# A change to a kernel

A Trainium2 kernel in Tile. Each change is traced through the code before it is run; then its result is given, and at the end why.

## The inputs

From the reference program:

~~~python
D_MODEL = 1024
BATCH = 1
SEQ = 256
DEPTH = 1
CHUNK = 64
Q_BLOCK = 2 * CHUNK
HEAD_DIM = 64
CONV_CH = 256
CONV_W = 3
SB_HEADS = 6
FOX_HEADS = 6
SB_DIM = SB_HEADS * HEAD_DIM
FOX_DIM = FOX_HEADS * HEAD_DIM
D_MIX = CONV_CH + SB_DIM + FOX_DIM
D_IN = 3 * CONV_CH + 3 * SB_DIM + 3 * FOX_DIM + FOX_HEADS
N_MOD = 6
N_EXPERTS = 32
TOP_K = 4
D_EXPERT = D_MODEL
SWIGLU_ALPHA = 1.702
SWIGLU_LIMIT = 7.0
EPS = 1e-6
kernel_name = 'hybrid_conv_stickbreak_fox_moe_adaln'
_drawn_inputs = setup_inputs
def setup_inputs(seed: int = 0) -> dict:
    key = jax.random.key(seed)
    ks = jax.random.split(key, 24)
    nrm = jax.random.normal
    f32 = jnp.float32
    L, D, E = DEPTH, D_MODEL, N_EXPERTS
    return {
        'x': nrm(ks[0], (BATCH, SEQ, D), f32),
        'c': nrm(ks[1], (BATCH, D), f32),
        'norm1_g': 1.0 + 0.05 * nrm(ks[2], (L, D), f32),
        'w_ada': 0.5 * D ** -0.5 * nrm(ks[3], (L, D, N_MOD * D), f32),
        'b_ada': 0.02 * nrm(ks[4], (L, N_MOD * D), f32),
        'w_in': D ** -0.5 * nrm(ks[5], (L, D, D_IN), f32),
        'conv_w': CONV_W ** -0.5 * nrm(ks[6], (L, CONV_W, CONV_CH), f32),
        'sb_q_g': 1.0 + 0.05 * nrm(ks[7], (L, HEAD_DIM), f32),
        'sb_k_g': 1.0 + 0.05 * nrm(ks[8], (L, HEAD_DIM), f32),
        'fox_q_g': 1.0 + 0.05 * nrm(ks[9], (L, HEAD_DIM), f32),
        'fox_k_g': 1.0 + 0.05 * nrm(ks[10], (L, HEAD_DIM), f32),
        'fox_f_b': 2.0 + 0.5 * nrm(ks[11], (L, FOX_HEADS), f32),
        'out_norm_g': 1.0 + 0.05 * nrm(ks[12], (L, D_MIX), f32),
        'w_out': D_MIX ** -0.5 * nrm(ks[13], (L, D_MIX, D), f32),
        'norm2_g': 1.0 + 0.05 * nrm(ks[14], (L, D), f32),
        'router_w': D ** -0.5 * nrm(ks[15], (L, D, E), f32),
        'router_b': 0.01 * nrm(ks[16], (L, E), f32),
        'w_mlp1': D ** -0.5 * nrm(ks[17], (L, E, D, 2 * D_EXPERT), f32),
        'b_mlp1': 0.01 * nrm(ks[18], (L, E, 2 * D_EXPERT), f32),
        'w_mlp2': D_EXPERT ** -0.5 * nrm(ks[19], (L, E, D_EXPERT, D), f32),
        'b_mlp2': 0.01 * nrm(ks[20], (L, E, D), f32),
    }
def setup_inputs(seed=0):
    import zlib
    import numpy as np
    out = dict(_drawn_inputs(seed))
    spreads = {}
    factors = {'sb_q_g': 5.896,
     'sb_k_g': 6.644,
     'fox_q_g': 6.262,
     'fox_k_g': 5.046,
     'router_b': 3.484,
     'b_mlp1': 28.214,
     'b_mlp2': 34.867}
    for name, (base, spread) in spreads.items():
        noise = np.random.default_rng([zlib.crc32(name.encode()), seed]).standard_normal(out[name].shape)
        drawn = base * np.exp(spread * noise) if base else spread * noise
        out[name] = __import__('jax').numpy.asarray(drawn.astype(out[name].dtype))
    for name, factor in factors.items():
        out[name] = (out[name] * factor).astype(out[name].dtype)
    return out
~~~

## The kernel

This version passes the check below.

~~~python
import itertools
from contextlib import ExitStack, contextmanager, nullcontext
import concourse.bass as bass
import concourse.tile as tile
from concourse import mybir
from concourse.masks import make_identity
from concourse._compat import with_exitstack
F32 = mybir.dt.float32
F32R = mybir.dt.float32r
BF16 = mybir.dt.bfloat16
I32 = mybir.dt.int32
U32 = mybir.dt.uint32
AF = mybir.ActivationFunctionType
ALU = mybir.AluOpType
AX = mybir.AxisListType
PSUM = bass.MemoryType.PSUM
P = 128
D = 1024
KD = D // P
S = 256
NT = S // P
NE = 32
TOPK = 4
HD = 64
EPS = 1e-6
BIG = -1.0e30
CH = 2048
KINDS = {"l": 7, "h": 8, "x": 2, "c": 3}
RING = "llllccchhhhhhxhhlllx"
CAP = 64
MORE = ((64, 32), (96, 64), (160, 64), (224, 32))
C_C, C_N1, C_N2, C_ON, C_CW, C_G = 0, 8, 16, 24, 32, 38
C_FB, C_RB, C_BC = 42, 48, 80
NP1 = 128
def bcast(ap, n):
    return ap.rearrange("p (a o) -> p a o", o=1).to_broadcast([ap.shape[0], ap.shape[1], n])
@with_exitstack
def trunk(ctx: ExitStack, tc: tile.TileContext, x_d, p1_d, p2_d, be_d, ada_d, win_d, wout_d, w1_d, w2_d, out_d):
    nc = tc.nc
    const = ctx.enter_context(tc.tile_pool(name="const", bufs=1))
    ring = ctx.enter_context(tc.tile_pool(name="ring", bufs=2))
    tmp = ctx.enter_context(tc.tile_pool(name="tmp", bufs=2))
    sm = ctx.enter_context(tc.tile_pool(name="sm", bufs=2))
    psA = ctx.enter_context(tc.tile_pool(name="psA", bufs=2, space=PSUM))
    psB = ctx.enter_context(tc.tile_pool(name="psB", bufs=2, space=PSUM))
    def big(kind, name):
        return ring.tile([P, CH], F32, tag=kind, bufs=KINDS[kind], name=name)
    def t2k(name, dtype=F32):
        return tmp.tile([P, 512], dtype, tag="t2", name=name)
    def t4o(name):
        return tmp.tile([P, 1024], F32, tag="o", bufs=1, name=name)
    def t1k(name, tag="aT"):
        return sm.tile([P, 256], F32, tag=tag, name=name)
    def pa(name):
        return psA.tile([P, 2, 512], F32, tag="A", name=name)
    def pj(name):
        return psB.tile([P, 512], F32, tag="J", name=name)
    def pb(name):
        return psB.tile([P, 512], F32, tag="B", name=name)
    last = []
    def mm(out, lhsT, rhs, start, stop):
        last[:] = [nc.tensor.matmul(out, lhsT, rhs, start=start, stop=stop, skip_group_check=True).ins]
    def turn(out, in_):
        last[:] = [nc.tensor.transpose(out, in_, ident).ins]
    def queue(*stages):
        for stage in stages:
            with tc.issue_after(last[0]) if last else nullcontext():
                stage()
    def mm3(out, lhsT, rhs, start, stop):
        for i, j in ((0, 0), (0, 1), (1, 0)):
            mm(out, lhsT[i].bitcast(F32R), rhs[j].bitcast(F32R), start and i + j == 0, stop and i == 1)
    def load(src, name, p=P, kind="l"):
        t = big(kind, name)[0:p, 0:src.shape[1]]
        nc.sync.dma_start(t, src)
        return t
    def split(t, name):
        hi, lo = big("h", f"{name}h"), big("h", f"{name}l")
        for i in range(2):
            cs = slice(i * CH // 2, (i + 1) * CH // 2)
            nc.scalar.copy(hi[:, cs].bitcast(F32R), t[:, cs])
            nc.vector.tensor_tensor(lo[:, cs].bitcast(F32R), t[:, cs], hi[:, cs], op=ALU.subtract)
        return hi, lo
    def view(pair, pattern, **kw):
        return tuple(t.rearrange(pattern, **kw) for t in pair)
    nc.scalar.preload_act_table_set("natural_log_exp_and_others")
    p1 = sm.tile([P, NP1], F32, tag="ox", name="p1")
    nc.scalar.dma_start(p1, p1_d)
    xr = const.tile([P, NT, D], F32, name="xr")
    nc.sync.dma_start(xr, x_d.rearrange("(t p) d -> p t d", p=P))
    fw, rw = t1k("fw"), t1k("rw")
    ident = const.tile([P, P], F32, name="ident")
    make_identity(nc, ident)
    one = const.tile([P, 1], F32, name="one")
    nc.vector.memset(one, 1.0)
    masks = big("c", "masks").rearrange("p (n c) -> p n c", c=P)
    nones, LT, NGE, zero, BD = (masks[:, i, :] for i in range(5))
    ONGT = masks[:, 5:7, :]
    NSB = masks[:, 7:10, :]
    NFX = masks[:, 10:13, :]
    ones = ONGT[:, 0, :]
    nc.vector.memset(ones, 1.0)
    nc.vector.memset(nones, -1.0)
    nc.vector.memset(zero, 0.0)
    def keep(out, src, fill, sign, op):
        nc.gpsimd.affine_select(out=out, in_=src, compare_op=op, fill=fill, base=0,
                                pattern=[[-sign, P]], channel_multiplier=sign)
    LE = sm.tile([P, P], F32, tag="ox", name="LE")
    keep(LE, ones, 0.0, -1, ALU.is_ge)
    keep(LT, ones, 0.0, -1, ALU.is_gt)
    keep(NGE, nones, 0.0, 1, ALU.is_ge)
    keep(ONGT[:, 1, :], ones, 0.0, 1, ALU.is_gt)
    GT = ONGT[:, 1, :]
    for t, sign, op in ((NSB, -1, ALU.is_gt), (NFX, 1, ALU.is_ge)):
        nc.vector.memset(t[:, 1, :], 0.0)
        for b in (0, 2):
            keep(t[:, b, :], zero, BIG, sign, op)
    nc.vector.memset(BD, 0.0)
    nc.vector.memset(BD[0:64, 0:64], 1.0)
    nc.vector.memset(BD[64:128, 64:128], 1.0)
    SELE = const.tile([P, NE], F32, name="SELE")
    for j in range(4):
        r = slice(32 * j, 32 * j + 32)
        nc.vector.tensor_copy(SELE[r, :], ident[r, r])
    SEL6 = SELE[:, 0:6]
    slots = const.tile([P, CAP + 32], F32, name="slots")
    iote = const.tile([P, NE], F32, name="iote")
    for t, base in ((slots, 1), (iote, 0)):
        n = t.shape[1]
        ints = t2k(f"iota{base}", I32)[:, 0:n]
        nc.gpsimd.iota(ints, pattern=[[1, n]], base=base, channel_multiplier=0)
        nc.vector.tensor_copy(t, ints)
    epsc = const.tile([P, 1], F32, name="epsc")
    nc.vector.memset(epsc, EPS)
    def rsqrt_mean(out, in_, n):
        nc.scalar.activation(out, in_, AF.Ln, scale=1.0 / n, bias=epsc)
        nc.scalar.activation(out, out, AF.Exp, scale=-0.5)
    hT2 = tuple(big("c", f"hT{i}").rearrange("p (k s) -> p k s", k=KD) for i in "hl")
    xn = big("x", "xn").rearrange("p (t d) -> p t d", t=NT)
    hT = big("x", "hT").rearrange("p (k s) -> p k s", k=KD)
    qkSB = big("x", "qkSB")
    v = big("x", "v").rearrange("p (t n) -> p t n", t=NT)
    ada, win, wout = {}, {}, {}
    order = "a0 a4 w0 a1 w6 a5 a2 a6 a3 a7 p0 w1 w7 p1 w2 w3 a8 a12 w4 a9 a16 w5 a10 a13 w8 a11 a17 w9 a14 a18 w10 a20 a15 w11 a19 a21 a22 a23 o1 o2 o3"
    for name in order.split():
        kind, c = name[0], int(name[1:])
        if kind == "p":
            nc.sync.dma_start((fw, rw)[c], p2_d[c])
        else:
            tiles, src = {"a": (ada, ada_d), "w": (win, win_d), "o": (wout, wout_d)}[kind]
            tiles[c] = load(src[c], name)
    be = const.tile([P, 768], F32, name="be")
    nc.sync.dma_start(be, be_d)
    silu = const.tile([P, KD], F32, name="silu")
    nc.scalar.activation(silu, p1[:, C_C:C_C + KD], AF.Exp, scale=-1.0)
    nc.vector.tensor_scalar(silu, silu, 1.0, None, op0=ALU.add)
    nc.vector.reciprocal(silu, silu)
    nc.vector.tensor_mul(silu, silu, p1[:, C_C:C_C + KD])
    silu_row = t4o("silurow")
    ps = pa("silurow").rearrange("p b n -> p (b n)")
    for k in range(KD):
        mm(ps[:, k * P:(k + 1) * P], silu[:, k:k + 1].to_broadcast([P, P]), ident, True, True)
    nc.scalar.copy(silu_row[:, 0:512], ps[:, 0:512])
    nc.vector.tensor_copy(silu_row[:, 512:D], ps[:, 512:D])
    mods = const.tile([P, 6, KD], F32, name="mods")
    bada = p1[:, C_BC:C_BC + 48].rearrange("p (m k) -> p m k", m=6)
    def mod(m, c):
        w = ada[4 * m + c].rearrange("p (i k) -> p i k", i=2)
        for i in range(2):
            k = 2 * c + i
            nc.vector.scalar_tensor_tensor(w[:, i], w[:, i], 1.0, silu_row, op0=ALU.mult, op1=ALU.mult,
                                           accum_out=mods[:, m, k:k + 1])
    def biased(m, n, c):
        cs = slice(2 * c, 2 * c + 2)
        nc.vector.tensor_tensor(mods[:, m:m + n, cs], mods[:, m:m + n, cs], bada[:, m:m + n, cs], op=ALU.add)
    def shift_scale(m, c, gain):
        biased(m, 2, c)
        cs = slice(2 * c, 2 * c + 2)
        nc.vector.scalar_tensor_tensor(mods[:, m + 1, cs], mods[:, m + 1, cs], 1.0, p1[:, gain + 2 * c:gain + 2 * c + 2],
                                       op0=ALU.add, op1=ALU.mult)
    def on_rows(ps, m, c):
        for i in range(2):
            mm(ps[:, i * P:(i + 1) * P], mods[:, m, 2 * c + i:2 * c + i + 1].to_broadcast([P, P]), ident, True, True)
    xn2 = const.tile([P, NT, D], F32, name="xn2")
    scratch = itertools.cycle((xn2[:, 0, :], xn2[:, 1, :]))
    for t in range(NT):
        ss = sm.tile([P, 1], F32, tag="ss", name=f"n1ss{t}")
        nc.scalar.activation(xn2[:, t, :], xr[:, t, :], AF.Square, accum_out=ss)
        rsqrt_mean(ss, ss, D)
        nc.vector.tensor_scalar(xn[:, t, :], xr[:, t, :], ss, None, op0=ALU.mult)
    t1, s1 = mods[:, 0, :], mods[:, 1, :]
    turned1 = {}
    def turn1(c):
        turned1[c] = pb(f"hTps{c}").rearrange("p (k s) -> p k s", k=2)
        for i in range(2):
            for t in range(NT):
                k = 2 * c + i
                turn(turned1[c][:, i, t * P:(t + 1) * P], xn[:, t, k * P:(k + 1) * P])
    def ada1(c):
        for m in range(2):
            mod(m, c)
        shift_scale(0, c, C_N1)
    def modulated1(c):
        for i in range(2):
            k = 2 * c + i
            tr = turned1[c][:, i, :]
            nc.vector.tensor_scalar(hT[:, k, :], tr, s1[:, k:k + 1], t1[:, k:k + 1], op0=ALU.mult, op1=ALU.add)
            nc.scalar.copy(hT2[0][:, k, :].bitcast(F32R), hT[:, k, :])
            nc.vector.tensor_tensor(hT2[1][:, k, :].bitcast(F32R), hT[:, k, :], hT2[0][:, k, :], op=ALU.subtract)
    gains = const.tile([P, 4], F32, name="gains")
    nc.vector.tensor_copy(gains, p1[:, C_G:C_G + 4])
    for j in (0, 2):
        nc.vector.tensor_scalar(gains[:, j:j + 1], p1[:, C_G + j:C_G + j + 1], HD ** -0.5, None, op0=ALU.mult)
    class Proj:
        def __init__(self, c, ps=None):
            self.c, self.ps = c, pj(f"pr{c}") if ps is None else ps
            self.w = view(split(win[c], f"win{c}"), "p (k n) -> p k n", k=KD)
            self.k = 0
        def steps(self, n=KD):
            a, b = (hT2, self.w) if 6 <= self.c <= 8 else (self.w, hT2)
            for k in range(self.k, self.k + n):
                for j in range(2):
                    mm3(self.ps[:, j * S:(j + 1) * S], [x[:, k, j * P:(j + 1) * P] for x in a], [x[:, k, :] for x in b],
                        k == 0 and j == 0, k == KD - 1)
            self.k += n
            return self.ps
    def proj(c):
        return Proj(c).steps()
    def v_cols(ps, c):
        at = (c - 6) * S
        nc.scalar.copy(v[:, :, at:at + S], ps.rearrange("p (t n) -> p t n", t=NT))
    def qk_norm(ps, i):
        sq = t2k(f"qksq{i}")
        nc.scalar.activation(sq, ps, AF.Square)
        ps2 = pb(f"qkss{i}")
        mm(ps2, BD, sq, True, True)
        rsqrt_mean(sq, ps2, HD)
        mixer, pair = i // 3, i % 3
        for j in range(2):
            nc.vector.scalar_tensor_tensor(qk[mixer][:, 2 * pair + j, :], ps[:, j * S:(j + 1) * S],
                                           gains[:, 2 * mixer + j:2 * mixer + j + 1],
                                           sq[:, j * S:(j + 1) * S], op0=ALU.mult, op1=ALU.mult)
    def two(t):
        return t[:, 0:768].rearrange("p (h s) -> p h s", h=2), t[:, 1024:1792].rearrange("p (h s) -> p h s", h=2)
    def sb_scores(pair):
        q, k = qk[0][:, 2 * pair, :], qk[0][:, 2 * pair + 1, :]
        ps = pa(f"sb{pair}")
        for blk in range(2):
            for j in range(2):
                r = slice(64 * j, 64 * j + 64)
                if blk == 0:
                    mm(ps[:, j, 0:256], k[r, 0:P], q[r, :], True, False)
                else:
                    mm(ps[:, j, 256:384], k[r, P:S], q[r, P:S], False, True)
        z = ps[:, :, 0:384]
        e, r = two(big("h", f"sbt{pair}"))
        nc.scalar.activation(e, z, AF.Abs)
        nc.scalar.activation(e, e, AF.Exp, scale=-1.0)
        nc.scalar.activation(e, e, AF.Ln, bias=1.0)
        nc.vector.scalar_tensor_tensor(r, z, 0.0, e, op0=ALU.max, op1=ALU.add)
        for b in (0, 2):
            blk_ = r[:, :, b * P:(b + 1) * P]
            nc.vector.tensor_mul(blk_, blk_, LT.rearrange("p (o s) -> p o s", o=1).to_broadcast([P, 2, P]))
        return ps, e, r
    def sb_weights(ps, e, r):
        for j in range(2):
            mm(ps[:, j, 0:384], NGE, r[:, j, :], False, False)
            mm(ps[:, j, P:S], nones, r[:, j, 256:384], False, True)
        for j in range(2):
            nc.vector.tensor_tensor(e[:, j, :], ps[:, j, 0:384], NSB.rearrange("p b s -> p (b s)"), op=ALU.add)
        nc.scalar.activation(e, e, AF.Exp)
        return e
    def values(w, chunk):
        ps = pb(f"pv{chunk}")
        head = 2 * (chunk - 2)
        for t in range(NT):
            for j in range(2):
                o = ps[64 * j:64 * j + 64, 0:256] if t == 0 else ps[64 * j:64 * j + 64, P:S]
                rhs = w[:, j, 0:256] if t == 0 else w[:, j, 256:384]
                mm(o, v[:, t, (head + j) * HD:(head + j + 1) * HD], rhs, t == 0, t == 1)
        sq = next(scratch)
        nc.scalar.copy(sq[:, 512:512 + S], ps[:, 0:S])
        nc.scalar.activation(sq[:, 0:S], sq[:, 512:512 + S], AF.Square)
        return sq
    def head_norm(sq, chunk):
        ps = pb(f"hnps{chunk}")
        mm(ps[:, 0:S], BD, sq[:, 0:S], True, True)
        rsqrt_mean(sq[:, 256:256 + S], ps[:, 0:S], HD)
        nc.vector.scalar_tensor_tensor(yT[:, chunk, :], sq[:, 512:512 + S], p1[:, C_ON + chunk:C_ON + chunk + 1],
                                       sq[:, 256:256 + S], op0=ALU.mult, op1=ALU.mult)
    logf = const.tile([P, NT, 6], F32, name="logf")
    def forget_gate():
        ps = pb("flog")
        for h in range(2):
            for j in range(4):
                k = 2 * j + h
                mm(ps[32 * j:32 * j + 32, :S], fw[:, 32 * k:32 * k + 32], hT[:, k, :], h == 0, h == 1)
        part = sm.tile([P, 256], F32, tag="part", name="flogp")
        nc.scalar.copy(part, ps[:, :S])
        ps = pb("flogt")
        for t in range(NT):
            mm(ps[:, 8 * t:8 * t + 6], part[:, t * P:(t + 1) * P], SEL6, True, True)
        f = sm.tile([P, NT, 6], F32, tag="f", name="f")
        g = sm.tile([P, NT, 6], F32, tag="f", name="g")
        nc.vector.tensor_tensor(f, ps[:, 0:16].rearrange("p (t n) -> p t n", t=NT)[:, :, 0:6],
                                p1[:, C_FB:C_FB + 6].rearrange("p (o n) -> p o n", o=1).to_broadcast([P, NT, 6]),
                                op=ALU.add)
        nc.scalar.activation(g, f, AF.Abs)
        nc.scalar.activation(g, g, AF.Exp, scale=-1.0)
        nc.scalar.activation(g, g, AF.Ln, bias=1.0)
        nc.vector.scalar_tensor_tensor(logf, f, 0.0, g, op0=ALU.min, op1=ALU.subtract)
    def fox_scores(pair):
        q, k = qk[1][:, 2 * pair, :], qk[1][:, 2 * pair + 1, :]
        tt = big("h", f"fxt{pair}")
        fa = tt[:, 0:512].rearrange("p (j t s) -> p j t s", j=2, t=2)
        w = tt[:, 1024:1792].rearrange("p (h s) -> p h s", h=2)
        for j in range(2):
            for t in range(NT):
                nc.scalar.activation(fa[:, j, t, :], LE, AF.Copy, scale=logf[:, t, 2 * pair + j:2 * pair + j + 1])
        ps = pa(f"fx{pair}")
        for blk in range(2):
            for j in range(2):
                r = slice(64 * j, 64 * j + 64)
                if blk == 0:
                    mm(ps[:, j, 0:P], q[r, 0:P], k[r, 0:P], True, False)
                else:
                    mm(ps[:, j, P:384], q[r, P:S], k[r, :], False, False)
        for j in range(2):
            h = 2 * pair + j
            mm(ps[:, j, 0:P], fa[:, j, 0, :], GT, False, False)
            mm(ps[:, j, P:S], logf[:, 0, h:h + 1].to_broadcast([P, P]), GT, False, False)
            mm(ps[:, j, P:384], fa[:, j, 1, :], ONGT.rearrange("p b s -> p (b s)"), False, True)
        st = sm.tile([P, 2, 3, 2], F32, tag="st", name=f"st{pair}")
        for j in range(2):
            nc.vector.tensor_tensor(w[:, j, :], ps[:, j, 0:384], NFX.rearrange("p b s -> p (b s)"), op=ALU.add)
            for b, cols in ((0, slice(0, P)), (1, slice(P, 384))):
                nc.vector.tensor_reduce(st[:, j, 0, b:b + 1], w[:, j, cols], axis=AX.X, op=ALU.max)
            nc.vector.tensor_scalar(st[:, j, 0, :], st[:, j, 0, :], -1.0, None, op0=ALU.mult)
            for b, cols in ((0, slice(0, P)), (1, slice(P, 384))):
                nc.scalar.activation(w[:, j, cols], w[:, j, cols], AF.Exp, bias=st[:, j, 0, b:b + 1],
                                     accum_out=st[:, j, 1, b:b + 1])
            nc.vector.reciprocal(st[:, j, 2, :], st[:, j, 1, :])
            for b, cols in ((0, slice(0, P)), (1, slice(P, 384))):
                nc.scalar.activation(w[:, j, cols], w[:, j, cols], AF.Copy, scale=st[:, j, 2, b:b + 1])
        return tt, w
    def fox_weights(tt, w, pair):
        ps = pa(f"fxT{pair}")
        wT = tt[:, 0:768].rearrange("p (h s) -> p h s", h=2)
        for j in range(2):
            for b in range(3):
                turn(ps[:, j, b * P:(b + 1) * P], w[:, j, b * P:(b + 1) * P])
        nc.scalar.copy(wT, ps[:, :, 0:384])
        return wT
    def conv_taps(ps, b):
        tt = next(scratch)
        nc.scalar.copy(tt[:, 0:S], ps[:, 0:S])
        vp = tt[:, 256:256 + S + 2]
        nc.vector.memset(vp[:, 0:2], 0.0)
        nc.vector.tensor_mul(vp[:, 2:], tt[:, 0:S], ps[:, S:2 * S])
        cw = p1[:, C_CW + 3 * b:C_CW + 3 * b + 3]
        y = sm.tile([P, S], F32, tag="part", name=f"cy{b}")
        nc.vector.tensor_scalar(y, vp[:, 0:S], cw[:, 0:1], None, op0=ALU.mult)
        nc.vector.scalar_tensor_tensor(y, vp[:, 1:S + 1], cw[:, 1:2], y, op0=ALU.mult, op1=ALU.add)
        nc.vector.scalar_tensor_tensor(y, vp[:, 2:S + 2], cw[:, 2:3], y, op0=ALU.mult, op1=ALU.add)
        return y
    def conv_out(ps, y, b):
        sq = next(scratch)
        nc.vector.tensor_mul(sq[:, 512:512 + S], y, ps[:, b * S:(b + 1) * S])
        nc.scalar.activation(sq[:, 0:S], sq[:, 512:512 + S], AF.Square)
        return sq
    g1 = sm.tile([P, D], F32, tag="xg", bufs=1, name="g1")
    g2 = const.tile([P, 512], F32, name="g2")
    t2, s2 = mods[:, 3, :], mods[:, 4, :]
    def gate_row(m, c):
        ps = pb(f"row{m}{c}")[:, 0:256]
        on_rows(ps, m, c)
        if m == 2:
            nc.scalar.copy(g1[:, 256 * c:256 * c + 256], ps)
        else:
            r = slice(0, 64) if c < 2 else slice(64, 128)
            nc.scalar.copy(g2[r, 256 * (c % 2):256 * (c % 2) + 256], ps[r, :])
    def gate_cols(m, c):
        mod(m, c)
        biased(m, 1, c)
    ops = {}
    def out_proj(t, ks, first=False, last=False, ns=(0, 1)):
        if t not in ops:
            ops[t] = pa(f"op{t}")
        ps = ops[t]
        for i, k in enumerate(ks):
            for n in ns:
                mm(ps[:, n, :], yT[:, k, t * P:(t + 1) * P], wout[k // 2][:, k % 2 * D + n * 512:k % 2 * D + (n + 1) * 512],
                   first and i == 0, last and i == len(ks) - 1)
    two_ps = pa("pr17")
    early = {}
    def begin(c, ps=None):
        early[c] = Proj(c, ps)
    def steps(c, n=KD):
        early[c].steps(n - early[c].k)
    queue(lambda: turn1(0),
          lambda: ada1(0),
          lambda: begin(0),
          lambda: turn1(1),
          lambda: modulated1(0),
          lambda: ada1(1),
          lambda: modulated1(1),
          lambda: begin(6),
          lambda: steps(0, 4),
          lambda: turn1(2),
          lambda: ada1(2),
          lambda: turn1(3),
          lambda: steps(6, 4),
          lambda: modulated1(2),
          lambda: ada1(3),
          lambda: steps(0, 6),
          lambda: modulated1(3),
          lambda: steps(6, 6),
          lambda: begin(1, two_ps[:, 0, :]),
          lambda: steps(1, 6),
          lambda: steps(0),
          lambda: steps(6),
          lambda: steps(1),
          lambda: begin(7, two_ps[:, 1, :]),
          lambda: steps(7))
    qk = [t.rearrange("p (i s) -> p i s", s=S) for t in (qkSB, big("h", "qkFX"))]
    yT = big("h", "yT").rearrange("p (k s) -> p k s", k=KD)
    for t in (qk[1], yT):
        nc.vector.tensor_copy(t[:, 0, 0:1], one)
    forget_gate()
    qk_norm(early[0].ps, 0)
    v_cols(early[6].ps, 6)
    qk_norm(early[1].ps, 1)
    v_cols(early[7].ps, 7)
    wout[0] = load(wout_d[0], "o0", kind="x")
    a2 = proj(2)
    s0 = sb_scores(0)
    gate_cols(2, 0)
    mod(3, 0)
    a3 = proj(3)
    s1_ = sb_scores(1)
    qk_norm(a2, 2)
    gate_row(2, 0)
    gate_cols(2, 1)
    w0 = sb_weights(*s0)
    mod(4, 0)
    a4 = proj(4)
    qk_norm(a3, 3)
    d0 = values(w0, 2)
    gate_row(2, 1)
    gate_cols(2, 2)
    shift_scale(3, 0, C_N2)
    w1 = sb_weights(*s1_)
    s2_ = sb_scores(2)
    mod(3, 1)
    a5 = proj(5)
    head_norm(d0, 2)
    qk_norm(a4, 4)
    d1 = values(w1, 3)
    f0 = fox_scores(0)
    gate_row(2, 2)
    gate_cols(2, 3)
    w2 = sb_weights(*s2_)
    mod(4, 1)
    a8 = proj(8)
    head_norm(d1, 3)
    qk_norm(a5, 5)
    v_cols(a8, 8)
    d2 = values(w2, 4)
    gate_row(2, 3)
    shift_scale(3, 1, C_N2)
    f1 = fox_scores(1)
    x0 = fox_weights(*f0, 0)
    mod(3, 2)
    a9 = proj(9)
    head_norm(d2, 4)
    d3 = values(x0, 5)
    y0 = conv_taps(a9, 0)
    f2 = fox_scores(2)
    x1 = fox_weights(*f1, 1)
    mod(4, 2)
    gate_cols(5, 0)
    a10 = proj(10)
    head_norm(d3, 5)
    d4 = values(x1, 6)
    y1 = conv_taps(a10, 1)
    shift_scale(3, 2, C_N2)
    gate_cols(5, 1)
    x2 = fox_weights(*f2, 2)
    mod(3, 3)
    a11 = proj(11)
    head_norm(d4, 6)
    d5 = values(x2, 7)
    gate_cols(5, 2)
    d6 = conv_out(a11, y0, 0)
    mod(4, 3)
    out_proj(0, (2, 3), first=True)
    head_norm(d5, 7)
    head_norm(d6, 0)
    gate_cols(5, 3)
    d7 = conv_out(a11, y1, 1)
    out_proj(0, (4, 5))
    head_norm(d7, 1)
    shift_scale(3, 3, C_N2)
    out_proj(0, (6, 7, 0, 1), last=True)
    weight = const.tile([P, NT, NE], F32, name="gate")
    ss2 = const.tile([P, NT, 2], F32, name="ss2")
    def residual(t, n):
        cs = slice(512 * n, 512 * n + 512)
        y = t2k(f"n2j{t}{n}")
        nc.vector.tensor_mul(y, ops[t][:, n, :], g1[:, cs])
        nc.vector.tensor_add(xr[:, t, cs], xr[:, t, cs], y)
        nc.scalar.activation(y, xr[:, t, cs], AF.Square, accum_out=ss2[:, t, n:n + 1])
    rstd2 = const.tile([P, NT], F32, name="rstd2")
    def norm2(t):
        r = rstd2[:, t:t + 1]
        nc.vector.tensor_add(r, ss2[:, t, 0:1], ss2[:, t, 1:2])
        rsqrt_mean(r, r, D)
        nc.scalar.activation(xn2[:, t, 0:512], xr[:, t, 0:512], AF.Copy, scale=r)
        nc.vector.tensor_scalar(xn2[:, t, 512:D], xr[:, t, 512:D], r, None, op0=ALU.mult)
    h2T = {}
    def turned2(t):
        h2T[t] = (sm.tile([P, D], F32, tag="xg", bufs=1, name="h2T") if t else t4o("h2T0")).rearrange("p (k s) -> p k s", k=KD)
        for b in range(2):
            ps = pb(f"h2ps{t}{b}")
            for i in range(4):
                k = 4 * b + i
                turn(ps[:, i * P:(i + 1) * P], xr[:, t, k * P:(k + 1) * P])
            o = h2T[t][:, 4 * b:4 * b + 4, :]
            ps = ps.rearrange("p (k s) -> p k s", k=4)
            if b:
                nc.vector.tensor_copy(o, ps)
            else:
                nc.scalar.copy(o, ps)
    logits = {}
    lg, mask, gi, top, idx, idf, tw, rs = [], [], [], [], [], [], [], []
    def router_tiles():
        all_ = t4o("router")
        at = 0
        for out, n in ((lg, NE), (mask, NE), (gi, NE), (top, 8), (idx, 8), (idf, 8), (tw, 8), (rs, 3)):
            for t in range(NT):
                out.append(all_[:, at:at + n])
                at += n
    def logit(t):
        ps = pb(f"lg{t}")
        for h in range(2):
            for j in range(4):
                k = 4 * h + j
                mm(ps[32 * j:32 * j + 32, 0:P], rw[:, NE * k:NE * (k + 1)], h2T[t][:, k, :], h == 0, h == 1)
        part = sm.tile([P, 256], F32, tag="part", name=f"lgp{t}")
        nc.scalar.copy(part[:, 0:P], ps[:, 0:P])
        logits[t] = part
    def route(t):
        ps = pb(f"lgt{t}")
        mm(ps[:, 0:NE], logits[t][:, 0:P], SELE, True, True)
        nc.vector.scalar_tensor_tensor(lg[t], ps[:, 0:NE], rstd2[:, t:t + 1], rc, op0=ALU.mult, op1=ALU.add)
        nc.vector.max(top[t], lg[t])
        nc.vector.max_index(idx[t].bitcast(U32), top[t], lg[t])
        nc.vector.tensor_copy(idf[t], idx[t].bitcast(U32))
        for i in range(TOPK):
            which = idf[t][:, i:i + 1]
            if i == 0:
                nc.vector.tensor_scalar(mask[t], iote, which, None, op0=ALU.is_equal)
            else:
                nc.vector.scalar_tensor_tensor(mask[t], iote, which, mask[t], op0=ALU.is_equal, op1=ALU.add)
    def gates(t):
        nc.vector.tensor_scalar(rs[t][:, 0:1], top[t][:, 0:1], -1.0, None, op0=ALU.mult)
        nc.scalar.activation(tw[t][:, 0:TOPK], top[t][:, 0:TOPK], AF.Exp, bias=rs[t][:, 0:1],
                             accum_out=rs[t][:, 1:2])
        nc.vector.reciprocal(rs[t][:, 2:3], rs[t][:, 1:2])
        nc.vector.tensor_scalar(tw[t][:, 0:TOPK], tw[t][:, 0:TOPK], rs[t][:, 2:3], None, op0=ALU.mult)
        for i in range(TOPK):
            which = idf[t][:, i:i + 1]
            w = tw[t][:, i:i + 1]
            if i == 0:
                nc.vector.tensor_scalar(weight[:, t, :], iote, which, w, op0=ALU.is_equal, op1=ALU.mult)
            else:
                nc.vector.tensor_scalar(gi[t], iote, which, w, op0=ALU.is_equal, op1=ALU.mult)
                nc.vector.tensor_add(weight[:, t, :], weight[:, t, :], gi[t])
    rc = const.tile([P, NE], F32, name="rc")
    rwk = rw.rearrange("p (k n) -> p k n", k=KD)
    part = t1k("rcp", "part")
    nc.vector.tensor_tensor(part.rearrange("p (k n) -> p k n", k=KD), rwk, bcast(t2, NE), op=ALU.mult)
    nc.vector.tensor_reduce(rc, part.rearrange("p (k n) -> p n k", k=KD), axis=AX.X, op=ALU.add)
    ps = pb("rc")
    mm(ps[:, 0:NE], one.to_broadcast([P, P]), rc, True, True)
    nc.vector.tensor_tensor(rc, ps[:, 0:NE], p1[:, C_RB:C_RB + NE], op=ALU.add)
    nc.vector.tensor_tensor(rwk, rwk, bcast(s2, NE), op=ALU.mult)
    for n in range(2):
        residual(0, n)
    pos = const.tile([P, NT, NE], F32, name="pos")
    def place(t):
        ps = pb(f"pos{t}")[:, 0:NE]
        if t:
            mm(ps, one.to_broadcast([P, P]), mask[0], True, False)
        mm(ps, LE, mask[t], t == 0, True)
        nc.vector.tensor_tensor(pos[:, t, :], ps, mask[t], op=ALU.mult)
    def onehot(oh, base, m, es, pos):
        at = slots[:, base:base + m].rearrange("p (o c) -> p o c", o=1).to_broadcast([P, len(es), m])
        nc.vector.tensor_tensor(oh, at, bcast(pos[:, es[0]:es[0] + len(es)], m), op=ALU.is_equal)
    def gather(ps, oh, t, w):
        for k in range(KD):
            mm(ps[:, k * w:(k + 1) * w], xn2[:, t, k * P:(k + 1) * P], oh.rearrange("p e c -> p (e c)"),
               t == 0 and k * w % 512 == 0, t == NT - 1)
    def modulated2(xg, ps, w):
        for k in range(KD):
            o = xg[:, k].rearrange("p e c -> p (e c)")
            if k % 2:
                nc.vector.tensor_scalar(o, ps[:, k * w:(k + 1) * w], s2[:, k:k + 1], t2[:, k:k + 1],
                                        op0=ALU.mult, op1=ALU.add)
            else:
                nc.scalar.activation(o, ps[:, k * w:(k + 1) * w], AF.Identity, scale=s2[:, k:k + 1], bias=t2[:, k:k + 1])
    def slots_first(sc, og, name):
        ps = pb(f"og{name}")
        for t in range(NT):
            turn(ps[:, t * P:(t + 1) * P], og[:, t].rearrange("p e c -> p (e c)"))
        nc.scalar.copy(sc, ps[:, 0:S])
    ready = {}
    class Prepare:
        def __init__(self, e):
            self.e = e
            self.oh = sm.tile([P, NT, 2, CAP], F32, tag="part", name=f"oh{e}")
            self.ps = pa(f"xg{e}").rearrange("p b m -> p (b m)")
        def half(self, t):
            onehot(self.oh[:, t], 0, CAP, [self.e, self.e + 1], pos[:, t])
            gather(self.ps, self.oh[:, t], t, 2 * CAP)
        def rest(self):
            e = self.e
            xg = sm.tile([P, KD, 2, CAP], F32, tag="xg", bufs=1, name=f"xg{e}")
            modulated2(xg, self.ps, 2 * CAP)
            og = sm.tile([P, NT, 2, CAP], F32, tag="part", name=f"og{e}")
            ox = sm.tile([P, NT, 2, 32], F32, tag="ox", name=f"ox{e}")
            sc = sm.tile([P, S], F32, tag="sc", name=f"sc{e}")
            for t in range(NT):
                if e == 0:
                    gates(t)
                onehot(ox[:, t], CAP, 32, [e, e + 1], pos[:, t])
                nc.vector.tensor_tensor(og[:, t], self.oh[:, t], bcast(weight[:, t, e:e + 2], CAP), op=ALU.mult)
            slots_first(sc, og, e)
            for i in range(2):
                ready[e + i] = xg[:, :, i, :], sc, ox[:, :, i, :]
    def prepare(e):
        p = Prepare(e)
        for t in range(NT):
            p.half(t)
        p.rest()
    out_proj(1, range(KD), True, True, (0,))
    turned2(0)
    norm2(0)
    residual(1, 0)
    out_proj(1, range(0, 4), True, False, (1,))
    logit(0)
    router_tiles()
    route(0)
    out_proj(1, range(4, KD), False, True, (1,))
    residual(1, 1)
    p0 = Prepare(0)
    queue(lambda: place(0), lambda: gate_row(5, 0), lambda: turned2(1), lambda: norm2(1), lambda: logit(1), lambda: route(1), lambda: p0.half(0), lambda: gate_row(5, 1), lambda: place(1), lambda: gate_row(5, 2), lambda: p0.half(1), lambda: gate_row(5, 3))
    ps = pb("cnt")
    for t in range(NT):
        mm(ps[0:1, 0:NE], one, mask[t], t == 0, t == NT - 1)
    cnt = const.tile([1, NE], I32, name="cnt")
    p0.rest()
    nc.vector.tensor_copy(cnt, ps[0:1, 0:NE])
    w1s, w2s = {}, {}
    todo = [(e, i) for e in range(NE) for i in range(12)]
    def prefetch(n):
        for _ in range(min(n, len(todo))):
            e, i = todo.pop(0)
            t = big(RING[(12 * e + i) % len(RING)], f"we{e}_{i}")
            nc.sync.dma_start(t, w1_d[e, i] if i < 8 else w2_d[e, i - 8])
            (w1s if i < 8 else w2s).setdefault(e, []).append(t)
    prefetch(len(RING))
    def expert_row(e, j, m):
        return ident[:, 4 * e + j:4 * e + j + 1].to_broadcast([P, m])
    def first(u, e, G, xg, m, name, a=None):
        n = 512 * m // P
        c = P // m // 2
        out = [u[m * q:m * q + m, 0:2 * n].rearrange("p (s n) -> p s n", s=2) for q in range(P // m)]
        for q, o in enumerate(out):
            b = be[:, 0:512].rearrange("p (s c n) -> p c s n", s=2, c=c)
            mm(o, expert_row(e, 2 * G + q // c, m), b[:, q % c], True, False)
        for k in range(KD):
            w = w1s[e][4 * G + k // 2][:, k % 2 * D:(k % 2 + 1) * D].rearrange("p (h s c n) -> p h c s n", h=2, s=2, c=c)
            for q, o in enumerate(out):
                mm(o, xg[:, k], w[:, q // c, q % c], False, k == KD - 1)
        t = t2k(f"sw{name}")
        gl, sg = t[:, 0:n], t[:, n:2 * n]
        if a is None:
            a = t1k(f"a{name}", "partp")
        ln = a[:, 0:n]
        nc.vector.tensor_scalar(gl, u[:, 0:n], 7.0, None, op0=ALU.min)
        nc.scalar.activation(sg, gl, AF.Sigmoid, scale=1.702)
        nc.vector.tensor_scalar(ln, u[:, n:2 * n], 7.0, -7.0, op0=ALU.min, op1=ALU.max)
        nc.vector.scalar_tensor_tensor(ln, ln, 1.0, gl, op0=ALU.add, op1=ALU.mult)
        nc.vector.tensor_mul(ln, ln, sg)
        return ln
    def turned(ln, m, aT, name):
        n = 512 * m // P
        ps = pb(f"aT{name}")
        for j in range(n // P):
            turn(ps[:, j * P:(j + 1) * P], ln[:, j * P:(j + 1) * P])
        nc.scalar.copy(aT.rearrange("p j s -> p (j s)"), ps[:, 0:n])
    def second(ps, e, G, aT, m):
        n = D * m // P
        if G == 0:
            for j in range(4):
                q, at = j * 256 // n, j * 256 % n
                mm(ps[m * q:m * q + m, at:at + 256], expert_row(e, j, m), be[:, 512:768], at == 0, False)
        jobs = []
        k = 4 * G
        for q in range(P // m):
            for j in range(n // 2 // P):
                jobs.append((aT[:, j, m * q:m * q + m], w2s[e][k // 2][:, k % 2 * D:(k % 2 + 1) * D]))
                k += 1
        for i, (lhsT, w) in enumerate(jobs):
            for q in range(P // m):
                mm(ps[m * q:m * q + m, 0:n], lhsT, w[:, q * n:(q + 1) * n], False, G == 1 and i == len(jobs) - 1)
    def scatter(o, sc, name):
        for t in range(NT):
            y = pa(f"y{name}_{t}")
            for h in range(2):
                mm(y[:, h, :], sc[:, t * P:(t + 1) * P], o[:, h * 512:h * 512 + 512], True, True)
            nc.vector.tensor_add(xr[:, t, :], xr[:, t, :], y.rearrange("p h m -> p (h m)"))
    def gather32(xg, oh, name):
        ps = pb(f"xg{name}")[:, 0:256]
        for t in range(NT):
            x = xn2[:, t, :].rearrange("p (k q i) -> p q k i", k=KD, q=4)
            for q in range(4):
                mm(ps[32 * q:32 * q + 32, :].rearrange("p (k i) -> p k i", k=KD), oh[:, t], x[:, q], t == 0, t == 1)
        nc.vector.transpose(xg.rearrange("p k c -> p (k c)"), ps)
        nc.vector.tensor_tensor(xg, xg, bcast(s2, 32), op=ALU.mult)
        nc.vector.tensor_tensor(xg, xg, bcast(t2, 32), op=ALU.add)
    def more(e, a, aT, base, m):
        name = f"{e}_{base}"
        n, c = D * m // P, P // m
        xg = t2k(f"xg{name}")[:, 0:KD * m].rearrange("p (k c) -> p k c", k=KD)
        og, sc = (t1k(f"{x}{name}", "part") for x in ("og", "sc"))
        og = og.rearrange("p (t e c) -> p t e c", t=NT, e=c)
        if base == CAP:
            oh = ready[e][2]
        else:
            oh = a[:, 0:NT * m].rearrange("p (t e c) -> p t e c", t=NT, e=1)
            past = sm.tile([P, NT, 1], F32, tag="past", bufs=1, name=f"past{name}")
            nc.vector.tensor_scalar(past, pos[:, :, e:e + 1], float(base), None, op0=ALU.subtract)
            for t in range(NT):
                onehot(oh[:, t], 0, m, [0], past[:, t])
            oh = oh[:, :, 0, :]
        if m == 32:
            gather32(xg, oh, name)
        else:
            ps = pa(f"xg{name}").rearrange("p b m -> p (b m)")
            for t in range(NT):
                gather(ps, oh[:, t].rearrange("p (e c) -> p e c", e=1), t, m)
            modulated2(xg.rearrange("p k (e c) -> p k e c", e=1), ps, m)
        for t in range(NT):
            nc.vector.tensor_scalar(og[:, t], oh[:, t:t + 1, :].to_broadcast([P, c, m]), weight[:, t, e:e + 1], None, op0=ALU.mult)
        slots_first(sc, og, name)
        us = pa(f"u{name}")
        ps = pa(f"o{name}")[:, 0, :]
        half = [slice(n // 2 * G % 256, n // 2 * G % 256 + n // 2) for G in range(2)]
        def inner_columns(G):
            first(us[:, G, :], e, G, xg, m, f"{name}_{G}", a[:, half[G]])
        def result(G):
            x = aT[:, half[G]].rearrange("p (j s) -> p j s", s=P)
            turned(a[:, half[G]], m, x, f"{name}_{G}")
            second(ps, e, G, x, m)
        inner_columns(0)
        if m == 32:
            inner_columns(1)
            result(0)
        else:
            result(0)
            inner_columns(1)
        result(1)
        o = t2k(f"o{name}")[:, 0:n]
        if c == 2:
            nc.vector.tensor_mul(o, ps[:, 0:n], g2)
        else:
            for q in range(c):
                r = slice(m * q, m * q + m)
                nc.vector.tensor_mul(o[r, :], ps[r, 0:n], g2[r, q % 2 * n:q % 2 * n + n])
        for t in range(NT):
            for i in range(c // 2):
                y = pa(f"y{name}_{t}{i}")
                for h in range(2):
                    r = slice(m * (2 * i + h), m * (2 * i + h) + m)
                    mm(y[:, h, 0:n], sc[r, t * P:(t + 1) * P], o[r, :], True, True)
                x = xr[:, t, 2 * i * n:2 * (i + 1) * n].rearrange("p (h n) -> p h n", h=2)
                nc.vector.tensor_add(x, x, y[:, :, 0:n])
    def if_more(n_e, e, a, aT, blocks=MORE):
        with tc.If(n_e > blocks[0][0]):
            more(e, a, aT, *blocks[0])
            if blocks[1:]:
                if_more(n_e, e, a, aT, blocks[1:])
    def overflow(e):
        n_e = nc.values_load(cnt[0:1, e:e + 1], min_val=0, max_val=S)
        if_more(n_e, e, t1k(f"am{e}", "partp"), t1k(f"aTm{e}"))
    @contextmanager
    def behind_branch():
        traced = nc.cur_bb.bb.instructions
        n, branch = len(traced), traced[-1].name
        yield
        for i in traced[n:]:
            if i.engine == mybir.EngineType.PE:
                tc.add_manual_dep(i, branch, mybir.DependencyInfo(mybir.DependencyClass.NoSync, mybir.DependencyReason.DATA))
    late = None
    for e in range(NE):
        if e:
            prefetch(4)
        xg, sc, _ = ready[e]
        aT = [t1k(f"aT{e}_{G}").rearrange("p (j s) -> p j s", j=2) for G in range(2)]
        if e == 0:
            overflow(e)
        with tc.issue_after(last[0]) if e else behind_branch():
            a = first(pj(f"u{e}_0"), e, 0, xg, CAP, f"{e}_0")
        if late:
            scatter(*late)
        turned(a, CAP, aT[0], f"{e}_0")
        a = first(pj(f"u{e}_1"), e, 1, xg, CAP, f"{e}_1")
        if e % 2 and e + 1 < NE:
            prepare(e + 1)
        ps = pj(f"o{e}")
        second(ps, e, 0, aT[0], CAP)
        if e:
            overflow(e)
        prefetch(8)
        turned(a, CAP, aT[1], f"{e}_1")
        second(ps, e, 1, aT[1], CAP)
        if e % 2 == 0:
            o = t4o(f"o{e}")
        for h in range(2):
            r = slice(64 * h, 64 * h + 64)
            nc.vector.tensor_mul(o[64 * (e % 2):64 * (e % 2) + 64, 512 * h:512 * h + 512], ps[r, :], g2[r, :])
        late = (o, sc, str(e)) if e % 2 else None
        del w1s[e], w2s[e]
    o, sc, _ = late
    ys = [pa(f"y{t}") for t in range(NT)]
    for h in range(2):
        cs = slice(512 * h, 512 * h + 512)
        for t in range(NT):
            mm(ys[t][:, h, :], sc[:, t * P:(t + 1) * P], o[:, cs], True, True)
            nc.vector.tensor_add(xr[:, t, cs], xr[:, t, cs], ys[t][:, h, :])
            (nc.sync, nc.scalar)[t].dma_start(out_d[t * P:(t + 1) * P, cs], xr[:, t, cs])
def _layout(inp):
    import numpy as np
    f = {k: np.asarray(v) for k, v in inp.items()}
    def cols(v, n=P):
        return v.reshape(-1, n).T
    def rows(v, n):
        return np.broadcast_to(v.reshape(1, -1), (P, n))
    w_in = f["w_in"][0]
    twice = lambda v: np.concatenate([v, v]).reshape(P, 1)
    fw = np.concatenate([w_in[:, 3072:], np.zeros((D, 26), np.float32)], axis=1)
    fw = fw.reshape(KD, P, 32).transpose(1, 0, 2).reshape(P, KD * 32)
    p1 = np.concatenate([
        cols(f["c"][0]), cols(f["norm1_g"][0]), cols(f["norm2_g"][0]), cols(f["out_norm_g"][0]),
        f["conv_w"][0].reshape(3, 2, P).transpose(2, 1, 0).reshape(P, 6),
        twice(f["sb_q_g"][0]), twice(f["sb_k_g"][0]), twice(f["fox_q_g"][0]), twice(f["fox_k_g"][0]),
        rows(f["fox_f_b"][0], 6), rows(f["router_b"][0], NE),
        cols(f["b_ada"][0]),
    ], axis=1)
    b1 = f["b_mlp1"][0].reshape(NE, 4, 256, 2).transpose(0, 1, 3, 2).reshape(NE * 4, 512)
    be = np.concatenate([b1, f["b_mlp2"][0].reshape(NE * 4, 256)], axis=1)
    rw = f["router_w"][0].reshape(KD, P, NE).transpose(1, 0, 2).reshape(P, KD * NE)
    w1 = f["w_mlp1"][0].reshape(NE, KD // 2, 2, P, 2, 2, 256, 2)
    w1 = w1.transpose(0, 4, 1, 3, 2, 5, 7, 6).reshape(NE, 8, P, CH)
    pick = []
    for m in range(2):
        q0 = 768 + m * 1152
        for pr in range(3):
            pick += [(q0 + 128 * pr, 128), (q0 + 384 + 128 * pr, 128)]
    pick += [(768 + 768, 384), (1920 + 768, 384)]
    pick += [(256, 128), (512, 128), (384, 128), (640, 128), (0, 256)]
    win = np.concatenate([w_in[:, a:a + n] for a, n in pick], axis=1)
    def blocks(w, n):
        return w.reshape(KD, P, -1, n).transpose(2, 1, 0, 3).reshape(-1, P, KD * n)
    return {
        "x": f["x"][0], "p1": p1, "p2": np.stack([fw, rw]), "be": be,
        "ada": f["w_ada"][0].reshape(D, 24, 2, P).transpose(1, 3, 2, 0).reshape(24, P, CH), "win": blocks(win, 256),
        "wout": f["w_out"][0].reshape(4, 2, P, D).transpose(0, 2, 1, 3).reshape(4, P, CH),
        "w1": w1,
        "w2": f["w_mlp2"][0].reshape(NE, 4, 2, P, D).transpose(0, 1, 3, 2, 4).reshape(NE, 4, P, CH),
    }
def kernel(**inputs):
    import numpy as np
    import concourse.bacc as bacc
    from concourse.bass_utils import run_bass_kernel_spmd
    arrays = {f"in_{k}": np.ascontiguousarray(v) for k, v in _layout(inputs).items()}
    nc = bacc.Bacc("TRN2", target_bir_lowering=False, num_devices=1)
    args = [nc.dram_tensor(k, v.shape, mybir.dt.from_np(v.dtype), kind="ExternalInput").ap() for k, v in arrays.items()]
    args.append(nc.dram_tensor("out", (S, D), F32, kind="ExternalOutput").ap())
    with tile.TileContext(nc) as tc:
        trunk(tc, *args)
    r = run_bass_kernel_spmd(nc, [arrays], core_ids=[0])
    return r.results[0]["out"].reshape(1, S, D)
~~~

## The check

Each version is built for the chip and then run in the instruction-level simulator with its race detector on. The run must end, and the outputs must be finite and agree with the reference within bounds. A version can fail by a data race, a semaphore race, a deadlock, NaN or inf, wrong values, a read of memory that it has not written, or a refusal by the build. The simulator fills memory that was never written with NaN and refuses most reads of bytes that still belong to an earlier tile. Tile gives a tile its slot at its first write; tiles of one tag take their slots in the order in which the code first writes them, while other ready work may be reordered; a deadlock over slots is found when the kernel is built.

## Change 1, to the kernel above

~~~diff
--- before.py
+++ after.py
@@ -129,6 +129,10 @@
         ints = t2k(f"iota{base}", I32)[:, 0:n]
         nc.gpsimd.iota(ints, pattern=[[1, n]], base=base, channel_multiplier=0)
         nc.vector.tensor_copy(t, ints)
+    quarter = const.tile([P, 4], F32, name="quarter")
+    nc.vector.memset(quarter, 0.0)
+    for j in range(4):
+        nc.vector.memset(quarter[32 * j:32 * j + 32, j:j + 1], 1.0)
     epsc = const.tile([P, 1], F32, name="epsc")
     nc.vector.memset(epsc, EPS)
     def rsqrt_mean(out, in_, n):
@@ -378,6 +382,8 @@
         else:
             r = slice(0, 64) if c < 2 else slice(64, 128)
             nc.scalar.copy(g2[r, 256 * (c % 2):256 * (c % 2) + 256], ps[r, :])
+            r = slice(32 * c, 32 * c + 32)
+            nc.vector.tensor_tensor(be[r, 512:768], be[r, 512:768], ps[r, :], op=ALU.mult)
     def gate_cols(m, c):
         mod(m, c)
         biased(m, 1, c)
@@ -659,6 +665,13 @@
         mm(ps[0:1, 0:NE], one, mask[t], t == 0, t == NT - 1)
     cnt = const.tile([1, NE], I32, name="cnt")
     p0.rest()
+    gateT = const.tile([P, S], F32, name="gateT")
+    for t in range(NT):
+        rep = sm.tile([P, 4, NE], F32, tag="part", name=f"gate4_{t}")
+        nc.vector.tensor_copy(rep, weight[:, t, :].rearrange("p (o n) -> p o n", o=1).to_broadcast([P, 4, NE]))
+        ps_ = pb(f"gateT{t}")[:, 0:P]
+        turn(ps_, rep.rearrange("p j n -> p (j n)"))
+        nc.scalar.copy(gateT[:, t * P:(t + 1) * P], ps_)
     nc.vector.tensor_copy(cnt, ps[0:1, 0:NE])
     w1s, w2s = {}, {}
     todo = [(e, i) for e in range(NE) for i in range(12)]
@@ -670,7 +683,8 @@
             (w1s if i < 8 else w2s).setdefault(e, []).append(t)
     prefetch(len(RING))
     def expert_row(e, j, m):
-        return ident[:, 4 * e + j:4 * e + j + 1].to_broadcast([P, m])
+        at = NE * j + e
+        return ident[:, at:at + 1].to_broadcast([P, m])
     def first(u, e, G, xg, m, name, a=None):
         n = 512 * m // P
         c = P // m // 2
@@ -701,10 +715,6 @@
         nc.scalar.copy(aT.rearrange("p j s -> p (j s)"), ps[:, 0:n])
     def second(ps, e, G, aT, m):
         n = D * m // P
-        if G == 0:
-            for j in range(4):
-                q, at = j * 256 // n, j * 256 % n
-                mm(ps[m * q:m * q + m, at:at + 256], expert_row(e, j, m), be[:, 512:768], at == 0, False)
         jobs = []
         k = 4 * G
         for q in range(P // m):
@@ -713,12 +723,20 @@
                 k += 1
         for i, (lhsT, w) in enumerate(jobs):
             for q in range(P // m):
-                mm(ps[m * q:m * q + m, 0:n], lhsT, w[:, q * n:(q + 1) * n], False, G == 1 and i == len(jobs) - 1)
-    def scatter(o, sc, name):
-        for t in range(NT):
-            y = pa(f"y{name}_{t}")
+                mm(ps[m * q:m * q + m, 0:n], lhsT, w[:, q * n:(q + 1) * n], G == 0 and i == 0, G == 1 and i == len(jobs) - 1)
+    def second_biases(ys):
+        for j in range(4):
+            g = t1k(f"gate{j}", "part")
+            nc.vector.tensor_scalar(g, gateT, quarter[:, j:j + 1], None, op0=ALU.mult)
+            for t in range(NT):
+                mm(ys[t][:, j // 2, j % 2 * 256:j % 2 * 256 + 256], g[:, t * P:(t + 1) * P], be[:, 512:768], j % 2 == 0, False)
+    def scatter(o, sc, name, bias=False):
+        ys = [pa(f"y{name}_{t}") for t in range(NT)]
+        if bias:
+            second_biases(ys)
+        for t, y in enumerate(ys):
             for h in range(2):
-                mm(y[:, h, :], sc[:, t * P:(t + 1) * P], o[:, h * 512:h * 512 + 512], True, True)
+                mm(y[:, h, :], sc[:, t * P:(t + 1) * P], o[:, h * 512:h * 512 + 512], not bias, True)
             nc.vector.tensor_add(xr[:, t, :], xr[:, t, :], y.rearrange("p h m -> p (h m)"))
     def gather32(xg, oh, name):
         ps = pb(f"xg{name}")[:, 0:256]
@@ -808,19 +826,20 @@
             prefetch(4)
         xg, sc, _ = ready[e]
         aT = [t1k(f"aT{e}_{G}").rearrange("p (j s) -> p j s", j=2) for G in range(2)]
-        if e == 0:
+        early = e < 2
+        if early:
             overflow(e)
-        with tc.issue_after(last[0]) if e else behind_branch():
+        with behind_branch() if early else tc.issue_after(last[0]):
             a = first(pj(f"u{e}_0"), e, 0, xg, CAP, f"{e}_0")
         if late:
-            scatter(*late)
+            scatter(*late, e == 2)
         turned(a, CAP, aT[0], f"{e}_0")
         a = first(pj(f"u{e}_1"), e, 1, xg, CAP, f"{e}_1")
         if e % 2 and e + 1 < NE:
             prepare(e + 1)
         ps = pj(f"o{e}")
         second(ps, e, 0, aT[0], CAP)
-        if e:
+        if not early:
             overflow(e)
         prefetch(8)
         turned(a, CAP, aT[1], f"{e}_1")
@@ -858,8 +877,8 @@
         rows(f["fox_f_b"][0], 6), rows(f["router_b"][0], NE),
         cols(f["b_ada"][0]),
     ], axis=1)
-    b1 = f["b_mlp1"][0].reshape(NE, 4, 256, 2).transpose(0, 1, 3, 2).reshape(NE * 4, 512)
-    be = np.concatenate([b1, f["b_mlp2"][0].reshape(NE * 4, 256)], axis=1)
+    b1 = f["b_mlp1"][0].reshape(NE, 4, 256, 2).transpose(1, 0, 3, 2).reshape(4 * NE, 512)
+    be = np.concatenate([b1, f["b_mlp2"][0].reshape(NE, 4, 256).transpose(1, 0, 2).reshape(4 * NE, 256)], axis=1)
     rw = f["router_w"][0].reshape(KD, P, NE).transpose(1, 0, 2).reshape(P, KD * NE)
     w1 = f["w_mlp1"][0].reshape(NE, KD // 2, 2, P, 2, 2, 256, 2)
     w1 = w1.transpose(0, 4, 1, 3, 2, 5, 7, 6).reshape(NE, 8, P, CH)
~~~

### Trace

1. The hunks, in order.
- H1: new const `quarter` [128,4], three-way written by vector memsets.
- H2: `gate_row`, m=5: scales `be[32c:32c+32, 512:768]` in place by `ps[r, :]` (tag B).
- H3: new const `gateT` [128,256]; `rep` (tag "part", bufs 2); two new tag-B PSUM tiles `gateT0`, `gateT1`, placed between the `cnt` matmuls and the `cnt` copy.
- H4: `expert_row` selects row `32*j + e`.
- H5: bias matmuls leave `second`; start becomes `G == 0 and i == 0`; new `second_biases`; `scatter` takes both tag-A tiles up front.
- H6: `overflow` runs early for e=0 and e=1; the bias is added in the scatter at e=2.
- H7: `be` rows reordered to (j, e).

2. H1. `quarter[32j:32j+32, j]` = 1 after a full zero memset. Partition starts are 0, 32, 64, 96. Every byte is written before `second_biases` reads it.

3. H7 and H4. `b1` transposes (E,4,256,2) to (4,E,2,256), so row = 32j+e. `first` calls `expert_row(e, 2*G + q//c, m)`, with j in 0..3, and the largest row is 96+31 = 127. Layout and selector agree.

4. H2. `on_rows` broadcasts gate columns 256c..256c+255 to all 128 partitions of `ps`. Rows 32c.. of `be` hold `b_mlp2[e, 256c:256c+256]`, so the product is bias times gate on matching columns. One input is SBUF, one is PSUM, and both start at 32c, which is legal for VectorE. The scalar copy and the vector read touch one bank of one tile; Tile serializes two engines on a bank within a tensor. All four c run in the `queue` before the expert loop.

5. H3, tag B slots (bufs 2). Does `gateT1` need the slot that `cnt` holds until its later copy? First writes in code order: `row53`, `cnt`, `og0` (inside `p0.rest()`), `gateT0`, `gateT1`.
- `cnt` holds one slot until `nc.vector.tensor_copy(cnt, ps[0:1, 0:NE])`.
- `og0` takes the other slot and frees it after `nc.scalar.copy(sc, ...)`.
- `gateT0` needs only a free slot. It can take the one `og0` frees, and `gateT1` can take it after the scalar copy into `gateT`.
- The `cnt` copy depends only on the two `cnt` matmuls, and ready work may be reordered. Even under strict rotation, that copy can run ahead and free its slot.

No cycle forms. The new code names its tile `ps_`, so `ps` still refers to the count tile.

6. H3, tag "part". `oh0` and `og0` hold the two slots. `oh0` is last read by the `og` multiplies and `og0` by the transposes in `slots_first`, all inside `p0.rest()`, so `gate4_0` and `gate4_1` follow them. `weight[:, t, :]` is fully written by `gates(t)` in `rest` for e=0. `rep` is [128 tokens, 4×32]; its transpose gives `gateT[32j+e, token]`. Both column halves are written, t=0 and t=1. The new const space is 1024 + 32 bytes a partition.

7. H5, start flags in `second`.
- m=64: n=512, four jobs per G. At G=0, i=0, q=0 starts partitions 0–63 and q=1 starts partitions 64–127. The Trainium skill, "PSUM — Partial Sum Buffer", states that a start clears bits over the bank only in the quadrants written, so neither start disturbs the other half.
- m=32: n=256, four jobs, and q=0..3 each start their own quadrant of `pa(o)[:, 0, :]`.

Each later matmul accumulates onto columns the first one wrote.

8. Does dropping the per-slot bias change the sum? Previously each routed token received weight × gate × (y + b2). Now the bias part is Σe weight[t,e] × gate × b2[e], added once for all tokens, including overflow tokens. `more` no longer adds bias because it goes through the same `second`. The totals match.

9. `second_biases`, PSUM bits for `ys[t]`:
- j=0: start, bank 0, columns 0:256, all four quadrants cleared.
- j=1: no start, columns 256:512, bits clear, so it overwrites.
- j=2 and j=3: the same pattern on bank 1.
- The scatter matmul with `not bias` = False then accumulates on all 512 columns of each bank, whose bits are set.

`g = gateT × quarter[:, j]` keeps rows 32j..32j+31, so the contraction over 128 rows picks block j of `be`. `y1_0` and `y1_1` are two live tiles and occupy different banks.

10. Slots at e=2, in `scatter(..., True)`.
- Tag A: both slots are needed together. The preceding A tiles are those of `overflow(1)` (closed inside its If) and `xg2` from `prepare(2)`, which is released after `modulated2` during e=1. Both slots are free.
- Tag "part": `gate0`..`gate3` rotate, and each is released after its two matmuls. `oh2` and `og2` finished inside `prepare(2)`.
- Later scatters, e=4..30: creating both tiles at the top changes nothing, since slots come at first write.

11. H6, slots at e=1. The order is now `overflow(1)`, `first(u1_0)`, `first(u1_1)`, `prepare(2)`.
- "aT": `aTm1` is written first, and `aT0_0` and `aT0_1` are finished by the end of e=0. `aT1_0` and `aT1_1` follow. This is the order e=0 already has, and at most two are live.
- "partp": `a0_0` and `a0_1` are consumed by `turned` in e=0, so `am1` finds a slot.
- "ox": `ox0` is read by `overflow(1)` before `ox2` is written.
- Tags A, B, t2 and part inside the If: no outside tile of these tags spans the block. The `u` and `o` tiles of tag J from e=0 are not used within it.

12. Weights for the early `overflow(1)`. Are all 12 chunks issued, and can they get slots? `prefetch(20)` covers 0..19, and `prefetch(8)` in e=0 covers 20..27. So `w1s[1]` (12..19) and `w2s[1]` (20..23) exist by then. `prefetch(4)` at e=1 adds 28..31.
- 28..31 are RING[8..11], kind h. They reuse the slots of `w2s[0]`, released after `second(0, 1)`, which precedes the If.
- 20..27 are l,l,l,l,c,c,c,h and reuse the slots of `w1s[0]`.
- The `prefetch(8)` at e=1 (32..39) reuses the slots of `w1s[1]` and is issued after the If in program order.

None of the loads 20..31 waits on work placed after the branch.

13. `behind_branch` at e=1 follows `overflow(1)` directly, so `traced[-1]` is the branch. Its edges point from later PE instructions back to the branch and add no cycle. The local name `early` replaces the projection dict, but `begin` and `steps` are not called after the first `queue`. For e≥2, `last[0]` comes from `second(e-1, 1)` in the same block.

14. Weighing. No fault was found. The riskiest new access is the `cnt` PSUM tile held across `gateT0` and `gateT1`. It is closed by the name `ps_` and by the `cnt` copy depending only on its two matmuls. Next is the accumulation onto the biases, closed by `j % 2 == 0` and `not bias`. The residual risks are SBUF space for `gateT` and a slot cycle around the moved If. The forecast is a pass.

Verdict before the run: it passes the check (chance of passing: 77 in 100).

### Result

The version passed the check.

## Why change 1 passed

A near version failed with a data race:

~~~text
PsumBankConflict: PSUM bank conflict (core 0): PE WRITE(y1_0_3172) and the earlier PE WRITE(y1_0_3172) both use PSUM bank 0, partitions 0-31, and nothing orders them: the earlier instruction is PE instruction #951 and engine PE is only synchronized with PE instructions through #922. PSUM collision: two Tensor Engine matmuls from different row tiles (stationary operands at SBUF partitions 0 and 32, tiling mode 32x128) write the same PSUM bank quadrant (partitions 0-127 and 0-127) without ordering. The PE array runs different row tiles of one tiling mode concurrently; on trn2 this is NRT error 1004 (PSUM_COLLISION) at 4 or more fp32 columns per matmul and silently wrong sums at 1-2 columns.
[cut]
~~~

From that version to this one:

~~~diff
--- before.py
+++ after.py
@@ -130,4 +130,8 @@
         nc.gpsimd.iota(ints, pattern=[[1, n]], base=base, channel_multiplier=0)
         nc.vector.tensor_copy(t, ints)
+    quarter = const.tile([P, 4], F32, name="quarter")
+    nc.vector.memset(quarter, 0.0)
+    for j in range(4):
+        nc.vector.memset(quarter[32 * j:32 * j + 32, j:j + 1], 1.0)
     epsc = const.tile([P, 1], F32, name="epsc")
     nc.vector.memset(epsc, EPS)
@@ -721,11 +725,15 @@
             for q in range(P // m):
                 mm(ps[m * q:m * q + m, 0:n], lhsT, w[:, q * n:(q + 1) * n], G == 0 and i == 0, G == 1 and i == len(jobs) - 1)
+    def second_biases(ys):
+        for j in range(4):
+            g = t1k(f"gate{j}", "part")
+            nc.vector.tensor_scalar(g, gateT, quarter[:, j:j + 1], None, op0=ALU.mult)
+            for t in range(NT):
+                mm(ys[t][:, j // 2, j % 2 * 256:j % 2 * 256 + 256], g[:, t * P:(t + 1) * P], be[:, 512:768], j % 2 == 0, False)
     def scatter(o, sc, name, bias=False):
-        for t in range(NT):
-            y = pa(f"y{name}_{t}")
-            if bias:
-                for j in range(4):
-                    r = slice(NE * j, NE * j + NE)
-                    mm(y[:, j // 2, j % 2 * 256:j % 2 * 256 + 256], gateT[r, t * P:(t + 1) * P], be[r, 512:768], j % 2 == 0, False)
+        ys = [pa(f"y{name}_{t}") for t in range(NT)]
+        if bias:
+            second_biases(ys)
+        for t, y in enumerate(ys):
             for h in range(2):
                 mm(y[:, h, :], sc[:, t * P:(t + 1) * P], o[:, h * 512:h * 512 + 512], not bias, True)
~~~

The likeliest break was the bias accumulation into the `y1_0` and `y1_1` tiles, where blocks j=0 and j=1 share one PSUM bank, as do j=2 and j=3.

The deciding rule is in the message and in the Trainium skill, "PSUM — Partial Sum Buffer": two TensorE writes from different row tiles of one tiling mode into one bank and quadrant collide unless ordered.

The near version multiplied `gateT[r, t * P:(t + 1) * P]` by `be[r, 512:768]` with `r = slice(NE * j, NE * j + NE)`. Each j was a 32-row tile writing partitions 0-127. The message names `y1_0_3172`, bank 0 and stationary operands at partitions 0 and 32, which matches j=0 and j=1. Their columns, 0:256 and 256:512, are disjoint, and that does not help. At 256 columns a matmul, the message gives NRT error 1004 on trn2 (not run on a chip).

This version selects the rows on VectorE: `nc.vector.tensor_scalar(g, gateT, quarter[:, j:j + 1], None, op0=ALU.mult)` zeroes 96 of the 128 rows. The matmul then reads `g[:, t * P:(t + 1) * P]` and `be[:, 512:768]` over all 128 partitions, so no row tiles arise. The row-tiled scatter in `more` is protected by `y[:, h, 0:n]`, one bank per row tile.

The trace in hindsight. Step 9 decided it, seeing the contraction over 128 rows through `quarter`, but it never named the row-tile collision this avoids; step 14 ranked `cnt` first.

Step 1: "three-way written" is false; five memsets write `quarter`.

Step 11 holds: at e=1 `overflow(1)` comes before `prepare(2)`, so `oh2` and `og2` are not yet written and no outside tile of tag "part" spans the If.

Step 4 rested on Tile's bank ordering, and steps 5 and 13 on builder behaviour that is not printed. The result settles the space for `gateT` and the slot cycle around the moved If.

To carry over. When a change adds matmuls whose operands are partition slices starting at 0, 32, 64 or 96, check whether two different row tiles write the same PSUM bank and quadrant, even at disjoint columns. Masking the rows and contracting over all 128 partitions, or giving each row tile its own bank, avoids the collision.
